# A change to a kernel

A Trainium2 kernel in Tile. Each change is traced through the code before it is run; then its result is given, and at the end why.

## The inputs

From the reference program:

~~~python
D_MODEL = 1024
BATCH = 1
SEQ = 1024
DEPTH = 1
BRANCH_WIDTH = D_MODEL
N_BRANCHES = 3
CHUNK = 128
GMLP_GROUPS = 8
GMLP_GROUP_DIM = BRANCH_WIDTH // GMLP_GROUPS
CONV_WIDTH = 31
XATTN_HEADS = 4
XATTN_HEAD_DIM = BRANCH_WIDTH // XATTN_HEADS
MEM_LEN = 256
OFF_A_U = 0
OFF_A_V = OFF_A_U + BRANCH_WIDTH
OFF_A_G = OFF_A_V + BRANCH_WIDTH
OFF_B_A = OFF_A_G + BRANCH_WIDTH
OFF_B_B = OFF_B_A + BRANCH_WIDTH
OFF_B_G = OFF_B_B + BRANCH_WIDTH
OFF_C_Q = OFF_B_G + BRANCH_WIDTH
OFF_C_G = OFF_C_Q + BRANCH_WIDTH
OFF_MERGE = OFF_C_G + BRANCH_WIDTH
N_IN = OFF_MERGE + N_BRANCHES * D_MODEL
RMS_EPS = 1e-6
LN_EPS = 1e-5
kernel_name = "hybrid_gmlp_conformer_xattn_gated_merge"
_first_inputs = setup_inputs
_narrow_inputs = setup_inputs
~~~

The reference program's inputs, by name, type and shape:

~~~text
x: float32 [1, 1024, 1024]
mem: float32 [1, 256, 1024]
norm_g: float32 [1, 1024]
mem_norm_g: float32 [1, 1024]
w_in: float32 [1, 1024, 11264]
gmlp_ln_g: float32 [1, 1024]
gmlp_ln_b: float32 [1, 1024]
w_s: float32 [1, 8, 128, 128]
b_s: float32 [1, 8, 128]
conv_w: float32 [1, 31, 1024]
conv_b: float32 [1, 1024]
conv_ln_g: float32 [1, 1024]
conv_ln_b: float32 [1, 1024]
w_kv: float32 [1, 1024, 2048]
w_branch: float32 [1, 3, 1024, 1024]
w_out: float32 [1, 1024, 1024]
final_norm_g: float32 [1024]
~~~

## The kernel

This version passes the check below. Parts that the changes do not touch are left out, as marked.

~~~python
from contextlib import ExitStack
import concourse.bass as bass
import concourse.tile as tile
from concourse import mybir
from concourse.masks import make_identity
from concourse._compat import with_exitstack
F32 = mybir.dt.float32
F32R = mybir.dt.float32r
AF = mybir.ActivationFunctionType
ALU = mybir.AluOpType
AX = mybir.AxisListType
PSUM = bass.MemoryType.PSUM
DRAM = bass.MemoryType.DRAM
P = 128
D = 1024
S = 1024
KT = D // P
TT = S // P
H = 512
M = 256
MT = M // P
HEADS = 4
HD = 256
TAPS = 31
PAD = TAPS - 1
RMS_EPS = 1e-6
LN_EPS = 1e-5
BLK_U, BLK_V, BLK_GA, BLK_BA, BLK_BB, BLK_GB, BLK_Q, BLK_GC, BLK_M0 = range(9)
(COL_NORM, COL_MEMN, COL_CLG, COL_CLB, COL_CB, COL_LNG, COL_LNB) = range(0, 56, 8)
# ... lines 30 to 36 stand in the diff
    wpool = ctx.enter_context(tc.tile_pool(name="wpool", bufs=2))
    slots = ctx.enter_context(tc.tile_pool(name="slots", bufs=NSLOT))
    small = ctx.enter_context(tc.tile_pool(name="small", bufs=2))
    dram = ctx.enter_context(tc.tile_pool(name="dram", bufs=1, space=DRAM))
    ps1 = ExitStack()
    bank1 = ps1.enter_context(tc.tile_pool(name="bank1", bufs=8, space=PSUM))
    uid = [0]
    def nm(s):
        uid[0] += 1
        return f"{s}_{uid[0]}"
    def slot(dt=F32, shape=(P, 1024), s="s"):
        return slots.tile(list(shape), dt, tag="slot", name=nm(s))
    def op(shape=(P, 2, H), s="op"):
        return wpool.tile(list(shape), F32R, tag="op", name=nm(s), bufs=NOP)
    def half(s="u"):
        return wpool.tile([P, H], F32, tag="half", name=nm(s), bufs=NHALF)
    def bank(s="b"):
        return bank1.tile([P, H], F32, tag="b", name=nm(s))
    def f(ap):
        return ap.bitcast(F32)
    def split(src, hi, lo):
        A.copy(hi, src)
        V.tensor_tensor(lo, src, f(hi), ALU.subtract)
    def keep(ins):
        tc.keep_in_program_order(ins)
    def raw_load(src, pin=False):
        raw = wpool.tile([P, 1024], F32, tag="raw", name=nm("raw"), bufs=NRAW)
        ins = nc.sync.dma_start(out=raw, in_=src)
        if pin:
            keep(ins)
        return raw
    def wchunk(src, raw=None):
        hi, lo = op((P, 1024), "whi"), op((P, 1024), "wlo")
        split(raw_load(src) if raw is None else raw, hi, lo)
        return hi, lo
    def flat(ps):
        return ps.rearrange("p a b -> p (a b)")
    def rsqrt(a, w):
        s = small.tile([P, w], F32, tag=f"rs_s{w}", name=nm("rs_s"))
        y = small.tile([P, w], F32, tag=f"rs_y{w}", name=nm("rs_y"))
        t = small.tile([P, w], F32, tag=f"rs_t{w}", name=nm("rs_t"))
        A.activation(out=s, in_=a, func=AF.Sqrt)
        V.reciprocal(out=y, in_=s)
        V.tensor_tensor(t, y, y, ALU.mult)
        V.tensor_tensor(t, t, a, ALU.mult)
# ... lines 82 to 102 stand in the diff
        else:
            sq = slot(shape=(P, w), s="sq")
            A.activation(out=sq, in_=src, func=AF.Square)
            V.tensor_tensor(acc_tile, acc_tile, sq, ALU.add)
    def store(dst, src):
        G.dma_start(out=dst, in_=src)
    def load(src, dt=F32, shape=(P, 1024), s="ld", eng=None):
        t = slot(dt, shape, s)
        (eng or (nc.sync if dt == F32 else G)).dma_start(out=t, in_=src)
        return t
    def spill(s, dt=F32, shape=(P, S)):
# ... lines 114 to 159 stand in the diff
    def k_out(e, ps):
        hd, e2 = divmod(e, 2)
        if e2 == 0:
            kks[hd] = slot(F32R, (P, 2, 2, M), "k")
        kk = kks[hd]
        tmp = half("kt")
        V.tensor_tensor(tmp[:, :M], ps[:, :M], mrb, ALU.mult)
        split(tmp[:, :M], kk[:, 0, e2, :], kk[:, 1, e2, :])
        if e2 == 1:
            store(kdram[hd], f(kks.pop(hd)))
    late = []
    xg = [None] * KT
    def x_gain(k):
        v = xr[k][:, :H]
        xg[k] = slot(F32R, (P, 2, H), "xg")
# ... lines 175 to 208 stand in the diff
        V.scalar_tensor_tensor(out=v, in0=v, scalar=c1(COL_NORM, k), in1=rb[:, c * H:(c + 1) * H],
                               op0=ALU.mult, op1=ALU.mult)
# ... lines 211 to 230 stand in the diff
                    k = 2 * c + kk2
                    ws = slice(kk2 * H, (kk2 + 1) * H)
# ... lines 233 to 239 stand in the diff
            tmp = half("vt")
            A.activation(out=tmp, in_=pst[m], func=AF.Copy, scale=mr[:, m:m + 1])
            for hh in range(2):
                hs = slice(hh * HD, (hh + 1) * HD)
                split(tmp[:, hs], vv[hh][:, 0, m, :], vv[hh][:, 1, m, :])
        for hh in range(2):
            store(vdram[hf * 2 + hh], f(vv[hh]))
    T1, T2, T3, T4 = [], [], [], []
    def combine(k):
        b11, b12 = xr[k][:, :H], xr[k][:, H:]
        b21, b22 = xr[k + 4][:, :H], xr[k + 4][:, H:]
        t1, t2 = half("t1"), half("t2")
        for lst, o, x0, x1 in ((T1, t1, b12, b11), (T2, t2, b22, t1), (T3, b12, b22, b12), (T4, b21, b21, t2)):
            V.tensor_tensor(o, x0, x1, ALU.subtract)
            q = slot(F32R, (P, 2, H), "T")
            split(o, q[:, 0, :], q[:, 1, :])
            lst.append(q)
    nx = 0
    vadram = spill("vad", shape=(TT, P, D))
    for th in range(2):
        va = [slot(s="va") for _ in range(4)]
        for ch in range(2):
            pst = [bank() for _ in range(4)]
            for c in range(4):
                hi, lo = wchunk(None, raw_load(wv[ch * 4 + c], True))
                for t in range(4):
                    ts_ = slice(t * P, (t + 1) * P)
                    for kk2 in range(2):
                        k = 2 * c + kk2
                        q = B[k // 4][1][k % 4] if th else xg[k]
                        ws = slice(kk2 * H, (kk2 + 1) * H)
                        for j, (a, w) in enumerate(((0, hi), (1, hi), (0, lo))):
                            T.matmul(pst[t], q[:, a, ts_], w[:, ws], start=(k == 0 and j == 0),
                                     stop=(k == KT - 1 and j == 2))
# ... lines 274 to 284 stand in the diff
                elif i % 2 == 0:
                    x_norm(i // 2, 0)
                    x_norm(i // 2 + 4, 0)
                else:
                    combine(i // 2)
            for t in range(4):
                A.activation(out=va[t][:, ch * H:(ch + 1) * H], in_=pst[t], func=AF.Gelu_apprx_tanh,
                             scale=1.0 if th else xrs[:, t:t + 1])
        mv = small.tile([P, 4, 2], F32, tag="mv", name=nm("mv"))
        for t in range(4):
            st = small.tile([P, 2, 6], F32, tag="st", name=nm("st"))
            for hf in range(2):
                V.bn_stats(out=st[:, hf, :], in_=va[t][:, hf * H:(hf + 1) * H])
            V.bn_aggr(out=mv[:, t, :], in_=st)
        va_a = small.tile([P, 4], F32, tag="vaa", name=nm("va_a"))
        V.tensor_scalar(va_a, mv[:, :, 1], LN_EPS, None, ALU.add)
        vr = rsqrt(va_a, 4)
        vm = small.tile([P, 4], F32, tag="vam", name=nm("va_m"))
        V.scalar_tensor_tensor(out=vm, in0=mv[:, :, 0], scalar=-1.0, in1=vr, op0=ALU.mult, op1=ALU.mult)
        for t in range(4):
            A.activation(out=va[t], in_=va[t], func=AF.Identity, scale=vr[:, t:t + 1], bias=vm[:, t:t + 1])
            store(vadram[th * 4 + t], va[t])
    pend = []
    def prod(ps, w, m, start, stop):
        for k in range(4):
            ks = slice(k * P, (k + 1) * P)
            for j, (a, b) in enumerate(((0, 0), (0, 1), (1, 0))):
                T.matmul(ps, w[:, a, ks], m[k][:, b, :], start=(start and k == 0 and j == 0),
                         stop=(stop and k == 3 and j == 2), skip_group_check=not start)
    def operand(src):
# ... lines 315 to 321 stand in the diff
        V.tensor_tensor(s1, a21, a22, ALU.add)
        V.tensor_tensor(s2, s1, a11, ALU.subtract)
        o11 = operand(a11)
        x, z = bank("x"), bank("z")
        prod(x, o11, B[0][0], True, True)
        p1 = half("p1")
# ... lines 328 to 339 stand in the diff
        prod(x, os2, T2, False, True)
        u2 = half("u2")
        A.copy(u2, x)
        os1 = operand(s1)
        y = bank("y")
        prod(y, os1, T1, True, True)
        os3 = operand(s3)
# ... lines 347 to 352 stand in the diff
        def fin1():
            prod(x, o22, T4, False, True)
        def fin2():
            prod(y, os4, B[1][1], False, True)
            V.tensor_tensor(ca[:, H:], y, u2, ALU.add)
            consume(ca, cb, x)
        pend.extend((fin1, fin2))
    def apply(func):
        def go(ca, cb, x):
            A.activation(out=ca, in_=ca, func=func)
            A.activation(out=cb[:, :H], in_=x, func=func)
            A.activation(out=cb[:, H:], in_=cb[:, H:], func=func)
        return go
    def finish(ca, cb, x):
        A.copy(cb[:, :H], x)
    def kept(fn, then):
        def go(ca, cb, x):
            fn(ca, cb, x)
            then(ca, cb)
        return go
    todo = []
    def pump(n):
        while n and todo:
            try:
                next(todo[0])
                n -= 1
            except StopIteration:
                todo.pop(0)
    cdram = [spill("cd") for _ in range(KT)]
    csum = slot(s="csum")
    def conv(e, g):
        cw = COL_CW + e * TAPS
        a = slot(s="conv") if e else csum
        V.tensor_scalar(a, g, col[:, cw + PAD:cw + PAD + 1], c1(COL_CB, e), ALU.mult, ALU.add)
        yield
        for j in range(PAD):
            n = S - PAD + j
            V.scalar_tensor_tensor(out=a[:, PAD - j:], in0=g[:, :n], scalar=col[:, cw + j:cw + j + 1],
                                   in1=a[:, PAD - j:], op0=ALU.mult, op1=ALU.add)
            yield
        store(cdram[e], a)
        if e:
            V.tensor_tensor(csum, csum, a, ALU.add)
            yield
    def to_dram(dst):
        def go(p):
            def then(ca, cb):
# ... lines 400 to 407 left out
    held = {}
    def hold(key):
        def then(ca, cb):
            held[key] = (ca, cb)
        return then
    def glu(p):
        def then(ca, cb):
# ... lines 415 to 422 left out
        keep(nc.sync.dma_start(out=ws, in_=wst[:, 2 * p:2 * p + 2, :]))
        keep(nc.sync.dma_start(out=bsb.rearrange("p g t -> p (g t)"),
                               in_=bs[:, 2 * p * P:(2 * p + 2) * P].broadcast_to([P, 2 * P])))
        G.affine_select(out=ws, in_=ws, pattern=[[0, 2], [1, P]], compare_op=ALU.is_ge, fill=0.0, base=0,
                        channel_multiplier=-1)
# ... lines 428 to 430 left out
        ps = bank("ws")[:, :2 * P]
# ... lines 432 to 435 left out
    def hold_u(p):
        def then(ca, cb):
# ... lines 438 to 445 left out
    def ugate(p):
        def then(ca, cb):
            ws, bsb = gate.pop(p)
            for i, (c, u) in enumerate(zip((ca, cb), held.pop("u"))):
                V.tensor_tensor(c, c, u, ALU.mult)
                g = 2 * p + i
                va = vas.pop(g, None) or va_load(g)
                for hf in range(2):
                    ps = bank("sp")
                    for t in range(4):
                        T.matmul(ps[:, t * P:(t + 1) * P], va[:, 4 * hf + t, :], ws[:, i, :], start=True, stop=True)
                    ps4 = ps.rearrange("p (a b) -> p a b", b=P)
                    V.scalar_tensor_tensor(out=ps4, in0=ps4, scalar=c1(COL_LNG, g),
                                           in1=bsb[:, i:i + 1, :].broadcast_to([P, 4, P]),
                                           op0=ALU.mult, op1=ALU.add)
                    hs = slice(hf * H, (hf + 1) * H)
                    V.tensor_tensor(c[:, hs], c[:, hs], ps, ALU.mult)
            to_dram(udram)(p)(ca, cb)
        return then
    SUMB = {"1": (0,), "2": (2,), "6": (0, 4, 6), "5": (4, 6), "7": (0, 4), "4": (6,), "3": (0, 2, 4, 6)}
    SUMO = {"1": (0,), "2": (2,), "6": (0, 4, 6), "5": (0, 4), "7": (4, 6), "4": (0, 2, 4, 6), "3": (6,)}
    sdram = {(w, i, j): [dram.tile([P, 2 * H], F32, name=nm("sw")) for _ in range(2)]
             for w in range(2) for i in SUMB for j in range(2)}
    unstored = []
    def flush():
        while unstored:
            store(*unstored.pop(0))
    def wsum(w, i, j):
        t = slot(F32R, s="ws")
        for n, b in enumerate((SUMB, SUMO)[w][i]):
            src = (wb1, wo)[w][b + j]
            if n:
                G.dma_start(out=f(t), in_=src, accum_op=ALU.add)
            else:
                nc.sync.dma_start(out=f(t), in_=src)
                flush()
            yield
        hi = slot(F32R, s="wsh")
        split(f(t), hi, t)
        unstored.extend(((sdram[w, i, j][0], f(hi)), (sdram[w, i, j][1], f(t))))
        yield
    sums = [wsum(w, i, j) for w in range(2) for i in SUMB for j in range(2)]
    def spump(n):
        while n and sums:
            try:
                next(sums[0])
                n -= 1
            except StopIteration:
# ... lines 494 to 499 stand in the diff
        for i, (blk, fn, then) in enumerate((
            (BLK_BB, sig, hold("b")),
            (BLK_BA, finish, glu(p)),
            (BLK_U, gelu, hold_u(p)),
            (BLK_GA, silu, ugate(p)),
            (BLK_GC, silu, to_dram(sgcdram)(p)),
            (BLK_GB, silu, to_dram(sgbdram)(p)),
            (BLK_Q, finish, to_dram(qdram)(p)),
            (BLK_M0, sig, to_dram(gdram[0])(p)),
# ... lines 509 to 525 stand in the diff
    order = [(n, d) for n in (0, 2) for d in range(KT)]
    raws = []
    def fetch(upto):
        for i in range(len(raws), min(upto, len(order))):
            raws.append(raw_load(wbr[order[i][0] // 2, order[i][1]], True))
    def weights(n, d):
# ... lines 532 to 550 stand in the diff
    psum = ctx.enter_context(tc.tile_pool(name="psum", bufs=4, space=PSUM))
    def acc(shape=(P, 2, H)):
        return psum.tile(list(shape), F32, tag="acc", name=nm("acc"))
    def misc():
        return acc()[:, 0, :]
    def proj(n, d, xhi, xlo, between=None):
        hi, lo = ready.pop((n, d), None) or weights(n, d)
        fetch(order.index((n, d)) + 1 + NFETCH)
        ps = acc()
        for k in range(KT):
            if k == 4 and between:
                between()
            ks = slice(k * P, (k + 1) * P)
            for j, (w, m) in enumerate(((hi, xhi), (hi, xlo), (lo, xhi))):
                for hf in range(2):
                    T.matmul(ps[:, hf, :], w[:, ks], m[k][:, hf * H:(hf + 1) * H],
                             start=(k == 0 and j == 0), stop=(k == KT - 1 and j == 2))
        return flat(ps)
    def merge(n, d, between=None):
        g = load(gdram[n][d], s="gate")
        ps = proj(n, d, bhi, blo, between)
        V.tensor_tensor(g, ps, g, ALU.mult)
# ... lines 573 to 575 left out
    def tokens(src, hd, tb, s):
        t = slot(shape=(P, 2, H), s=s)
        for d in range(2):
            nc.sync.dma_start(out=t[:, d, :], in_=src[2 * hd + d][:, tb * H:(tb + 1) * H])
        return t
    def att_q(n):
# ... lines 582 to 585 left out
        for d in range(2):
            qf = wpool.tile([P, H], F32, tag="sum", name=nm("qf"), bufs=NSUM)
            nc.sync.dma_start(out=qf, in_=qdram[2 * hd + d][:, tb * H:(tb + 1) * H])
            split(qf, qh[:, d, :], ql[:, d, :])
        unit[n] = (qh, ql)
    def att_softmax(n):
        q = unit.pop(n)
        kk = kv[n // 2][0]
        ps = acc((P, 4, M))
        for i in range(4):
            for d in range(2):
                for j, (a, b) in enumerate(((0, 0), (1, 0), (0, 1))):
# ... lines 598 to 600 left out
        V.tensor_reduce(out=nmx, in_=ps, axis=AX.X, op=ALU.max)
# ... lines 602 to 604 left out
        for i in range(4):
            A.activation(out=ex[:, i, :], in_=ps[:, i, :], func=AF.Exp, bias=nmx[:, i:i + 1], scale=1.0 / 16.0,
                         accum_out=sm[:, i:i + 1])
        rc = small.tile([P, 4], F32, tag="rc", name=nm("rc"))
        V.reciprocal(out=rc, in_=sm)
# ... lines 610 to 612 left out
    def att_probs(n):
        ex = unit.pop(n)
        ps = acc((P, MT, H))
        for m in range(MT):
            for i in range(4):
                T.transpose(ps[:, m, i * P:(i + 1) * P], ex[:, i, m * P:(m + 1) * P], ident)
        hi = slot(F32R, (P, MT, H), "phi")
        lo = slot(F32R, (P, MT, H), "plo")
        split(ps, hi, lo)
        unit[n] = (hi, lo)
    def att_out(n):
        hd, tb = divmod(n, 2)
        p2 = unit.pop(n)
        vv = kv[hd][1]
        sg = tokens(sgcdram, hd, tb, "sgc")
        ps = acc()
        for d in range(2):
            for m in range(MT):
                for j, (a, b) in enumerate(((0, 0), (0, 1), (1, 0))):
                    T.matmul(ps[:, d, :], vv[:, a, m, d * P:(d + 1) * P], p2[b][:, m, :],
                             start=(m == 0 and j == 0), stop=(m == MT - 1 and j == 2))
        V.tensor_tensor(sg, ps, sg, ALU.mult)
# ... lines 635 to 640 left out
    def events(i):
        for n, at in enumerate(ATT):
# ... lines 643 to 646 left out
        for n, at in enumerate(ATT):
# ... lines 648 to 651 left out
    for e in range(NPRE, KT):
        branch_tile(e, load(udram[e], s="bra"))
        if e == EQ:
            att_q(0)
    merged = [None] * KT
    for d in range(KT):
        merged[d] = merge(0, d, lambda: events(2 * d))
# ... lines 659 to 664 stand in the diff
        if 2 * (e // 2) < NSPILL:
            branch_tile(e, load(brcdram[e], s="brc"))
        else:
            bhi[e] = slot(F32R, s="bhi")
            blo[e] = slot(F32R, s="blo")
            for tb in range(2):
                hs = slice(tb * H, (tb + 1) * H)
                split(unit[2 * (e // 2) + tb][:, e % 2, :], bhi[e][:, hs], blo[e][:, hs])
    cm = []
# ... lines 674 to 680 stand in the diff
    def normed(e):
        V.scalar_tensor_tensor(out=cm[e], in0=cm[e], scalar=c1(COL_CLG, e), in1=crb, op0=ALU.mult, op1=ALU.mult)
        A.activation(out=cm[e], in_=cm[e], func=AF.Silu, bias=c1(COL_CLB, e))
        sg = load(sgbdram[e], s="sgb", eng=G)
        V.tensor_tensor(cm[e], cm[e], sg, ALU.mult)
    for d in range(KT):
        g = merge(2, d, conv_rstd if d == 4 else None)
# ... lines 688 to 704 stand in the diff
                normed(e)
    def swload(w, i, tag):
        r = []
        for j in range(2):
            hl = []
            for v in range(2):
                t = op((P, 1024), "sw") if tag else slot(F32R, s="sw")
                keep(nc.sync.dma_start(out=f(t), in_=sdram[w, i, j][v]))
                hl.append(t)
            r += [(hl[0][:, k * H:(k + 1) * H], hl[1][:, k * H:(k + 1) * H]) for k in range(2)]
        return r
    def top(v, neg=False):
        q = slot(F32R, (P, 2, H), "q")
        if neg:
            A.mul(q[:, 0, :], v, -1.0)
            V.scalar_tensor_tensor(out=q[:, 1, :], in0=v, scalar=-1.0, in1=f(q[:, 0, :]), op0=ALU.mult,
                                   op1=ALU.subtract)
        else:
            split(v, q[:, 0, :], q[:, 1, :])
        return q[:, 0, :], q[:, 1, :]
    def top2(v):
        hi = wpool.tile([P, H], F32R, tag="sum", name=nm("bhi"), bufs=NSUM)
# ... lines 727 to 739 stand in the diff
            g = slot(shape=(P, 2, H), s="gate")
            for v in range(2):
                nc.sync.dma_start(out=g[:, v, :], in_=gdram[1][4 * r + 2 * j + v][:, c * H:(c + 1) * H])
            t += [g[:, 0, :], g[:, 1, :]]
        return t
    def copies(ps, mk):
        r = [mk() for _ in range(4)]
        for o, v in zip(r, ps):
            A.copy(o, v)
        return r
    def blend(r, c, ps, add, o):
        g = gates(r, c)
        for t in range(4):
            v = ps[t]
            if add:
                V.tensor_tensor(add[t], v, add[t], ALU.add)
                v = add[t]
            V.tensor_tensor(g[t], v, g[t], ALU.mult)
# ... lines 758 to 764 left out
    pxy = [acc() for _ in range(4)]
    px, py = [[pxy[2 * i + j][:, v, :] for j in range(2) for v in range(2)] for i in range(2)]
    oprod(px, sw1, o11, True)
    o21 = [top(v) for v in b21]
    t1 = [slot(shape=(P, 2, H), s="t1") for _ in range(2)]
# ... lines 770 to 772 left out
    p1 = [wpool.tile([P, 1024], F32, tag="raw", name=nm("p1"), bufs=NRAW) for _ in range(2)]
    p1 = copies(px, lambda it=iter(range(4)): (lambda k: p1[k // 2][:, (k % 2) * H:(k % 2 + 1) * H])(next(it)))
    oprod(py, sw2, o21, True)
# ... lines 776 to 779 left out
    blend(0, 0, py, p1, ALU.add)
    oprod(px, sw6, o6, False)
    sw5 = swload(0, "5", False)
    o5 = [top(v, True) for v in t1]
    u2 = copies(px, lambda: wpool.tile([P, H], F32, tag="sum", name=nm("u2"), bufs=NSUM))
    oprod(py, sw5, o5, True)
# ... lines 786 to 789 left out
    oprod(px, sw7, o7, False)
    sw4 = swload(0, "4", False)
    for k in range(4):
        V.tensor_tensor(b21[k], b11[k], b21[k], ALU.add)
    o4 = [top(v, True) for v in b21]
    u3 = copies(px, lambda: half("u3"))
    blend(1, 1, py, u3, ALU.subtract)
    oprod(px, sw4, o4, False)
# ... lines 798 to 801 left out
    oprod(py, sw3, o3, False)
    wn = swload(1, "2", False)
    blend(0, 1, py, u2, ALU.add)
    gf = merged
    def gop(v):
        o = op()
        split(v, o[:, 0, :], o[:, 1, :])
        return o[:, 0, :], o[:, 1, :]
    def gop2(v):
        hi = wpool.tile([P, H], F32R, tag="sum", name=nm("ahi"), bufs=NSUM)
        lo = wpool.tile([P, H], F32R, tag="half", name=nm("alo"), bufs=NHALF)
        split(v, hi, lo)
        return hi, lo
    def quad(r, c):
        return [gf[4 * r + k][:, c * H:(c + 1) * H] for k in range(4)]
    def sums4(dst, x0, x1, o=ALU.subtract):
# ... lines 818 to 852 stand in the diff
    o, w = [gop2(v) for v in a12], wn
    wn = swload(1, "6", False)
    yload(0)
    fg = load(fng.broadcast_to([P, D]), s="fg")
    s1 = [slot(shape=(P, 2, H), s="s1") for _ in range(2)]
    s1 = [s1[k // 2][:, k % 2, :] for k in range(4)]
# ... lines 859 to 861 left out
    yadd(0, 0, px)
    oprod(py, o, w, True)
    o, w = [gop(v) for v in a11], wn
    wn = swload(1, "5", False)
    yadd(0, 0, py, 1)
    oprod(px, o, w, False)
    o, w = [gop2(v) for v in s1], wn
    wn = swload(1, "7", False)
    yadd(0, 1, px, 0, ALU.subtract)
    oprod(py, o, w, True)
# ... lines 872 to 874 left out
    yadd(1, 1, py)
    oprod(px, o, w, False)
    o, w = [gop2(v) for v in a22], wn
    wn = swload(1, "3", False)
    yadd(1, 1, px, 1, ALU.subtract)
    oprod(px, o, w, False)
# ... lines 881 to 895 stand in the diff
NPRE = 3
NRDY = 2
NFETCH = 3
NSLOT = 39
NRAW = 3
NOP = 6
# ... lines 902 to 907 stand in the diff
    n = w.shape[1] // P
    return np.ascontiguousarray(w.reshape(KT, P, n, P).transpose(2, 1, 0, 3)).reshape(n, P, KT * P)
def _pack_t(w):
    import numpy as np
    return np.ascontiguousarray(w.reshape(4, 2, P, 2, H).transpose(3, 0, 2, 1, 4)).reshape(8, P, 2 * H)
def _col(v):
    return v.reshape(KT, P).T
def kernel(**inputs):
# ... lines 916 to 920 left out
    mem = i["mem"][0]
    w_in = i["w_in"][0]
    w_kv = i["w_kv"][0]
    conv_w = i["conv_w"][0]
    cw = conv_w.T.reshape(KT, P, TAPS).transpose(1, 0, 2).reshape(P, KT * TAPS)
    vecs = [_col(i[n][0]) for n in ("norm_g", "mem_norm_g", "conv_ln_g", "conv_ln_b", "conv_b", "gmlp_ln_g", "gmlp_ln_b")]
    arrays = {
        "in_xt": x.T.reshape(KT, P, S),
        "in_x": x,
# ... lines 930 to 937 stand in the diff
        "in_wst": i["w_s"][0].transpose(2, 0, 1),
        "in_bs": i["b_s"][0].reshape(1, D),
        "in_cols": np.concatenate(vecs + [cw], axis=1),
        "in_fng": i["final_norm_g"].reshape(1, D),
    }
# ... lines 943 to 945 left out
    out = nc.dram_tensor("out_0", (S, D), F32, kind="ExternalOutput").ap()
    with tile.TileContext(nc) as tc:
        trunk(tc, *args, out)
    r = run_bass_kernel_spmd(nc, [arrays], core_ids=[0])
    return r.results[0]["out_0"].reshape(1, S, D)
~~~

## The check

Each version is built for the chip and then run in the instruction-level simulator with its race detector on. The run must end, and the outputs must be finite and agree with the reference within bounds. A version can fail by a data race, a semaphore race, a deadlock, NaN or inf, wrong values, a read of memory that it has not written, or a refusal by the build. The simulator fills memory that was never written with NaN and refuses most reads of bytes that still belong to an earlier tile. Tile gives a tile its slot at its first write; tiles of one tag take their slots in the order in which the code first writes them, while other ready work may be reordered; a deadlock over slots is found when the kernel is built.

## Change 1, to the kernel above

~~~diff
--- before.py
+++ after.py
@@ -30,7 +30,7 @@
 COL_CW = 56
 NCOL = COL_CW + KT * TAPS
 @with_exitstack
-def trunk(ctx, tc, xt, x, memt, wf, wv, wkf, wkv, wbr, wb1, wo, wst, bs, cols, fng, out):
+def trunk(ctx, tc, xt, x, memt, wf, wv, wkf, wkv, mem, wbr, wb1, wo, wst, bs, cols, fng, out):
     nc = tc.nc
     V, A, G, T = nc.vector, nc.scalar, nc.gpsimd, nc.tensor
     const = ctx.enter_context(tc.tile_pool(name="const", bufs=1))
@@ -82,21 +82,32 @@
         V.tensor_scalar(t, t, -0.5, 1.5, ALU.mult, ALU.add)
         V.tensor_tensor(y, y, t, ALU.mult)
         return y
-    def mean_rsqrt(ssum, n, eps, ps):
-        for i in range(n):
-            T.matmul(ps[:, i:i + 1], ssum[:, i * P:(i + 1) * P], ones[:, 0:1], start=True, stop=True)
+    def mean_rsqrt(ss, n, eps):
         a = small.tile([P, n], F32, tag=f"ms{n}", name=nm("ms"))
-        V.tensor_scalar(a, ps[:, :n], 1.0 / D, eps, ALU.mult, ALU.add)
+        V.tensor_scalar(a, ss, 1.0 / D, eps, ALU.mult, ALU.add)
         return rsqrt(a, n)
-    def spread(r, n, dst, mk):
+    def diagonals(r, n):
+        rh = small.tile([P, n], F32R, tag=f"rh{n}", name=nm("rh"))
+        rl = small.tile([P, n], F32R, tag=f"rl{n}", name=nm("rl"))
+        split(r, rh, rl)
+        groups = []
         for i0 in range(0, n, 4):
             w = min(4, n - i0)
+            dg = wpool.tile([P, 2, 4, P], F32R, tag="op", name=nm("dg"), bufs=NOP)
+            for j, v in enumerate((rh, rl)):
+                V.tensor_tensor(dg[:, j, :w, :], ident[:, None, :].broadcast_to([P, w, P]),
+                                f(v)[:, i0:i0 + w, None].broadcast_to([P, w, P]), ALU.mult)
+            groups.append((i0, w, dg))
+        return groups
+    def spread(groups, dst, mk):
+        for i0, w, dg in groups:
             ps = mk()
-            for i in range(w):
-                dg = small.tile([P, P], F32, tag="dg", name=nm("dg"), bufs=4)
-                V.tensor_scalar(dg, ident, r[:, i0 + i:i0 + i + 1], None, ALU.mult)
-                T.matmul(ps[:, i * P:(i + 1) * P], ones, dg, start=True, stop=True)
+            for j in range(2):
+                T.matmul(ps[:, :w * P], onesr, dg[:, j, :w, :].rearrange("p a b -> p (a b)"), start=(j == 0),
+                         stop=(j == 1))
             A.copy(dst[:, i0 * P:(i0 + w) * P], ps[:, :w * P])
+    def square(src, dst):
+        A.activation(out=src, in_=src, func=AF.Square, accum_out=dst)
     def sumsq(src, acc_tile, first, w):
         if first:
             A.activation(out=acc_tile, in_=src, func=AF.Square)
@@ -114,46 +125,54 @@
         return dram.tile(list(shape), dt, name=nm(s))
     ones = const.tile([P, P], F32, name="ones")
     G.memset(ones, 1.0)
-    onesd = const.tile([P, P], F32, name="onesd")
-    G.memset(onesd, 1.0 / D)
+    onesd = const.tile([P, P], F32R, name="onesd")
+    onesr = const.tile([P, P], F32R, name="onesr")
     ident = const.tile([P, P], F32, name="ident")
     make_identity(nc, ident)
     col = const.tile([P, NCOL], F32, name="col")
     A.dma_start(out=col, in_=cols)
     def c1(base, k):
         return col[:, base + k:base + k + 1]
-    ahead = []
-    def kv_ahead(n):
-        i = len(ahead)
-        while i < min(n, 2 * KT):
-            t = slot(s="kvraw")
-            keep(nc.sync.dma_start(out=t, in_=wkf[i] if i < KT else wkv[i - KT]))
-            ahead.append(t)
-            i += 1
-    ahead.append(slot(s="kvraw"))
     mraw = [slot(shape=(P, 4, M), s="mraw") for _ in range(2)]
-    keep(nc.sync.dma_start(out=ahead[0][:, :H], in_=wkf[0][:, :H]))
-    keep(nc.sync.dma_start(out=mraw[0][:, :2, :], in_=memt[0][:, :2, :]))
-    keep(nc.sync.dma_start(out=mraw[0][:, 2:, :], in_=memt[0][:, 2:, :]))
-    keep(nc.sync.dma_start(out=ahead[0][:, H:], in_=wkf[0][:, H:]))
-    keep(nc.sync.dma_start(out=mraw[1], in_=memt[1]))
-    kv_ahead(2)
+    kraw = [slot(s="kvraw") for _ in range(KT)]
     xr = [None] * KT
+    def sload(dst, src):
+        keep(nc.sync.dma_start(out=dst, in_=src))
+    def kload(i, v=slice(0, 2 * H)):
+        sload(kraw[i][:, v], wkf[i][:, v])
+    def mload(j):
+        v = slice(2 * (j % 2), 2 * (j % 2) + 2)
+        sload(mraw[j // 2][:, v, :], memt[j // 2][:, v, :])
     def x_load(k):
         xr[k] = slot(s="xr")
-        keep(nc.sync.dma_start(out=xr[k], in_=xt[k]))
+        sload(xr[k], xt[k])
+    kload(0, slice(0, H))
+    mload(0)
+    kload(0, slice(H, 2 * H))
+    for j in range(1, 4):
+        mload(j)
+        kload(j)
+    mtok = [slot(s="mtok") for _ in range(MT)]
+    kload(4)
+    for t in range(MT):
+        sload(mtok[t], mem[t * P:(t + 1) * P, :])
+    warm = bank("warm")
+    for _ in range(NWARM):
+        T.matmul(warm[:, :P], ones, ones, start=True, stop=True)
+    A.copy(onesr, ones)
+    A.mul(onesd, ones, 1.0 / D)
     mhi2 = [slot(F32R, (P, 4, M), "mhi") for _ in range(2)]
     mlo2 = [slot(F32R, (P, 4, M), "mlo") for _ in range(2)]
     mhi = [mhi2[k // 4][:, k % 4, :] for k in range(KT)]
     mlo = [mlo2[k // 4][:, k % 4, :] for k in range(KT)]
-    for k in range(KT):
+    def mem_gain(k):
         src = mraw[k // 4][:, k % 4, :]
         A.activation(out=mhi[k], in_=src, func=AF.Copy, scale=c1(COL_MEMN, k))
         V.scalar_tensor_tensor(out=mlo[k], in0=src, scalar=c1(COL_MEMN, k), in1=f(mhi[k]),
                                op0=ALU.mult, op1=ALU.subtract)
     mrb = const.tile([P, M], F32, name="mrb")
-    xsum = slot(s="xsum")
-    kv_ahead(3)
+    mss = small.tile([P, MT], F32, tag="mss", name="mss", bufs=1)
+    xss = small.tile([P, TT], F32, tag="xss", name="xss", bufs=1)
     kdram = [spill("kd", F32, (P, 2, 2, M)) for _ in range(HEADS)]
     vdram = [spill("vd", F32, (P, 2, MT, HD)) for _ in range(HEADS)]
     kks = {}
@@ -175,34 +194,55 @@
         A.activation(out=xg[k][:, 0, :], in_=v, func=AF.Copy, scale=c1(COL_NORM, k))
         V.scalar_tensor_tensor(out=xg[k][:, 1, :], in0=v, scalar=c1(COL_NORM, k), in1=f(xg[k][:, 0, :]),
                                op0=ALU.mult, op1=ALU.subtract)
-    for e in range(KT):
-        kv_ahead(e + NAHEAD)
-        x_load(e)
-        if e:
-            hi, lo = wchunk(None, ahead[e])
-        else:
-            hi, lo = op((P, 1024), "whi"), op((P, 1024), "wlo")
-            for v in (slice(0, H), slice(H, 2 * H)):
-                split(ahead[0][:, v], hi[:, v], lo[:, v])
-        ps = bank()
-        for k in range(KT):
-            ks = slice(k * P, (k + 1) * P)
-            for j, (w, m) in enumerate(((hi, mhi), (hi, mlo), (lo, mhi))):
-                T.matmul(ps[:, :M], w[:, ks], m[k], start=(k == 0 and j == 0), stop=(k == KT - 1 and j == 2))
-        late.append((e, ps))
-        if e == 0:
-            msum = slot(s="msum")[:, :M]
-            for k in range(KT):
-                sumsq(mraw[k // 4][:, k % 4, :], msum, k == 0, M)
-        if e == E0:
-            mr = mean_rsqrt(msum, MT, RMS_EPS, bank())
-        if e == E1:
-            spread(mr, MT, mrb, bank)
-        if e >= E1:
-            while late:
-                k_out(*late.pop(0))
-        if e >= XLAG:
-            x_gain(e - XLAG)
+    vraw = [None] * KT
+    def v_load(i):
+        if i < KT:
+            vraw[i] = slot(s="kvraw")
+            sload(vraw[i], wkv[i])
+    for g in range(2):
+        pst = [bank() for _ in range(4)]
+        for j in range(4):
+            i = 4 * g + j
+            if i == 0:
+                hi, lo = op((P, 1024), "whi"), op((P, 1024), "wlo")
+                for kk2 in range(2):
+                    v = slice(kk2 * H, (kk2 + 1) * H)
+                    split(kraw[0][:, v], hi[:, v], lo[:, v])
+                    mem_gain(kk2)
+            else:
+                hi, lo = wchunk(None, kraw[i])
+                if g == 0:
+                    mem_gain(2 * j)
+                    mem_gain(2 * j + 1)
+            for kk2 in range(2):
+                k = 2 * j + kk2
+                for e in range(4):
+                    ks = slice(kk2 * H + e * P, kk2 * H + (e + 1) * P)
+                    for n, (w, m) in enumerate(((hi, mhi), (hi, mlo), (lo, mhi))):
+                        T.matmul(pst[e][:, :M], w[:, ks], m[k], start=(k == 0 and n == 0),
+                                 stop=(k == KT - 1 and n == 2))
+            if i < 3:
+                kload(5 + i)
+            x_load(i)
+            if i >= 5:
+                v_load(i - 5)
+            if i == 3:
+                for t in range(MT):
+                    square(mtok[t], mss[:, t:t + 1])
+                mr = mean_rsqrt(mss, MT, RMS_EPS)
+                mdg = diagonals(mr, MT)
+            if i == 5:
+                spread(mdg, mrb, bank)
+            if i >= 4:
+                x_gain(i - 4)
+            if i >= 6:
+                for _ in range(2):
+                    k_out(*late.pop(0))
+        if g == 0:
+            k3 = half("k3")
+            A.copy(k3[:, :M], pst[3][:, :M])
+            pst[3] = k3
+        late.extend((4 * g + e, pst[e]) for e in range(4))
     B = [[[None] * 4 for _ in range(2)] for _ in range(2)]
     def x_norm(k, c):
         v = xr[k][:, c * H:(c + 1) * H]
@@ -211,20 +251,24 @@
         q = slot(F32R, (P, 2, H), "B")
         split(v, q[:, 0, :], q[:, 1, :])
         B[k // 4][c][k % 4] = q
-    nsq = 0
+    xtok = {}
+    def xt_load(t):
+        xtok[t] = slot(s="xtok")
+        sload(xtok[t], x[t * P:(t + 1) * P, :])
     def squares(n):
-        nonlocal nsq
-        for k in range(nsq, min(nsq + n, KT)):
-            sumsq(xr[k], xsum, k == 0, S)
-            nsq = k + 1
+        for _ in range(n):
+            t = min(xtok)
+            square(xtok.pop(t), xss[:, t:t + 1])
+            if t + NRAW < TT:
+                xt_load(t + NRAW)
     for hf in range(2):
         pst = [bank() for _ in range(MT)]
         for c in range(4):
-            kv_ahead(KT + hf * 4 + c + NAHEAD)
-            hi, lo = wchunk(None, ahead[KT + hf * 4 + c])
             i = hf * 4 + c
-            if i < XLAG:
-                x_gain(KT - XLAG + i)
+            hi, lo = wchunk(None, vraw[i])
+            v_load(i + 3)
+            if i < 4:
+                x_gain(4 + i)
             for m in range(MT):
                 ms = slice(m * P, (m + 1) * P)
                 for kk2 in range(2):
@@ -233,7 +277,13 @@
                     for j, (a, w) in enumerate(((mhi, hi), (mlo, hi), (mhi, lo))):
                         T.matmul(pst[m], a[k][:, ms], w[:, ws], start=(k == 0 and j == 0),
                                  stop=(k == KT - 1 and j == 2))
-            if i >= SQ0:
+            if i < 2:
+                for _ in range(2):
+                    k_out(*late.pop(0))
+            if i == 1:
+                for t in range(NRAW):
+                    xt_load(t)
+            if i >= 3:
                 squares(1)
         vv = [slot(F32R, (P, 2, MT, HD), "v") for _ in range(2)]
         for m in range(MT):
@@ -274,11 +324,13 @@
                 i = ch * 4 + c
                 if th == 0:
                     if i == 0:
-                        squares(KT)
-                        xrs = mean_rsqrt(xsum, TT, RMS_EPS, bank())
+                        squares(3)
+                        xrs = mean_rsqrt(xss, TT, RMS_EPS)
+                        xdg = diagonals(xrs, TT)
+                    elif i == 1:
                         rb = slot(s="rb")
-                        spread(xrs, TT, rb, bank)
-                    else:
+                        spread(xdg, rb, bank)
+                    if i >= 1:
                         for _ in range(2 if i == 7 else 1):
                             x_norm(nx, 1)
                             nx += 1
@@ -315,7 +367,7 @@
         o = op()
         split(src, o[:, 0, :], o[:, 1, :])
         return o
-    def pair(blk, p, consume):
+    def pair(blk, p, consume, last=False):
         r0, r1 = raw_load(wf[blk, 2 * p]), raw_load(wf[blk, 2 * p + 1])
         a11, a12, a21, a22 = r0[:, :H], r0[:, H:], r1[:, :H], r1[:, H:]
         s1, s2, s3, s4 = [wpool.tile([P, H], F32, tag="sum", name=nm("sum"), bufs=NSUM) for _ in range(4)]
@@ -328,12 +380,15 @@
         A.copy(p1, x)
         if pend:
             pend.pop(0)()
-        o12 = operand(a12)
+        ca, cb = slot(s="ca"), slot(s="cb")
+        def second():
+            o12 = operand(a12)
+            prod(z, o12, B[1][0], True, True)
+            V.tensor_tensor(ca[:, :H], z, p1, ALU.add)
         V.tensor_tensor(s3, a11, a21, ALU.subtract)
         V.tensor_tensor(s4, a12, s2, ALU.subtract)
-        prod(z, o12, B[1][0], True, True)
-        ca, cb = slot(s="ca"), slot(s="cb")
-        V.tensor_tensor(ca[:, :H], z, p1, ALU.add)
+        if not last:
+            second()
         if pend:
             pend.pop(0)()
         os2 = operand(s2)
@@ -347,6 +402,8 @@
         prod(x, os3, T3, False, True)
         u3 = half("u3")
         A.copy(u3, x)
+        if last:
+            second()
         V.tensor_tensor(cb[:, H:], y, u3, ALU.add)
         o22 = operand(a22)
         os4 = operand(s4)
@@ -494,6 +551,11 @@
                 sums.pop(0)
                 if not sums:
                     flush()
+    bhi, blo = [None] * KT, [None] * KT
+    def branch_tile(e, val):
+        bhi[e] = slot(F32R, s="bhi")
+        blo[e] = slot(F32R, s="blo")
+        split(val, bhi[e], blo[e])
     bra = {}
     sig, silu, gelu = apply(AF.Sigmoid), apply(AF.Silu), apply(AF.Gelu_apprx_tanh)
     for p in range(4):
@@ -509,17 +571,20 @@
             (BLK_M0 + 2, sig, to_dram(gdram[2])(p)),
             (BLK_M0 + 1, sig, to_dram(gdram[1])(p)),
         )):
-            if p == 3 and i == 9:
+            if p == 3 and i == 8:
                 for e in range(NPRE):
                     bra[e] = load(udram[e], s="bra")
             if i == 2:
                 spatial_load(p)
             spump(1)
-            pair(blk, p, kept(fn, then))
+            if (p, i) == (3, 9):
+                for e in range(NPRE):
+                    branch_tile(e, bra[e])
+            pair(blk, p, kept(fn, then), (p, i) == (3, 9))
             if i == 3:
                 for g in range(2 * p, 2 * p + NVA):
                     vas[g] = va_load(g)
-            pump(PUMP[i])
+            pump(PUMP[i] if (p, i) != (3, 8) else 1)
             spump(SPUMP)
     spump(10 ** 6)
     ready = {}
@@ -532,19 +597,12 @@
         i = order.index((n, d))
         fetch(i + 1)
         return wchunk(None, raws[i])
-    bhi, blo = [None] * KT, [None] * KT
-    def branch_tile(e, val):
-        bhi[e] = slot(F32R, s="bhi")
-        blo[e] = slot(F32R, s="blo")
-        split(val, bhi[e], blo[e])
     kv = {}
     def kv_load(hd):
         kv[hd] = (load(kdram[hd], F32R, (P, 2, 2, M), "k"), load(vdram[hd], F32R, (P, 2, MT, HD), "v"))
     for d in range(NRDY):
         ready[0, d] = weights(0, d)
     pend.pop(0)()
-    for e in range(NPRE):
-        branch_tile(e, bra[e])
     kv_load(0)
     pend.pop(0)()
     ps1.close()
@@ -659,6 +717,13 @@
         events(2 * d + 1)
         pump(PUMPA)
     pump(10 ** 6)
+    csr = wchunk(None, csum)
+    def tokmean(v):
+        ps = acc()
+        for hf in range(2):
+            for j in range(2):
+                T.matmul(ps[:, hf, :], onesd, v[j][:, hf * H:(hf + 1) * H], start=(j == 0), stop=(j == 1))
+        return ps
     for d in range(NRDY):
         ready[2, d] = weights(2, d)
     for e in range(KT):
@@ -674,7 +739,18 @@
     csq = crb = crs = None
     def conv_rstd():
         nonlocal crs
-        crs = mean_rsqrt(csq, TT, LN_EPS, misc())
+        ps = flat(tokmean(wchunk(None, csq)))
+        a, s, y = slot(s="ca"), slot(s="cs"), slot(s="crb")
+        for hf in range(2):
+            v = slice(hf * H, (hf + 1) * H)
+            V.tensor_scalar(a[:, v], ps[:, v], LN_EPS, None, ALU.add)
+            A.activation(out=s[:, v], in_=a[:, v], func=AF.Sqrt)
+            V.reciprocal(out=y[:, v], in_=s[:, v])
+            V.tensor_tensor(s[:, v], y[:, v], y[:, v], ALU.mult)
+            V.tensor_tensor(s[:, v], s[:, v], a[:, v], ALU.mult)
+            V.tensor_scalar(s[:, v], s[:, v], -0.5, 1.5, ALU.mult, ALU.add)
+            V.tensor_tensor(y[:, v], y[:, v], s[:, v], ALU.mult)
+        crs = y
     def center(e):
         V.tensor_tensor(cm[e], cm[e], csum, ALU.subtract)
         sumsq(cm[e], csq, e == 0, S)
@@ -688,17 +764,13 @@
         V.tensor_tensor(merged[d], merged[d], g, ALU.add)
         if d == 0:
             cm = [load(cdram[e], s="cm", eng=G) for e in range(KT)]
-            ps = acc()
-            for hf in range(2):
-                T.matmul(ps[:, hf, :], onesd, csum[:, hf * H:(hf + 1) * H], start=True, stop=True)
-            A.copy(csum, flat(ps))
+            A.copy(csum, flat(tokmean(csr)))
             csq = slot(s="csq")
         if d < 4:
             center(2 * d)
             center(2 * d + 1)
         if d == 4:
-            crb = slot(s="crb")
-            spread(crs, TT, crb, misc)
+            crb = crs
             normed(0)
         elif d > 4:
             for e in range(3 * d - 14, min(3 * d - 11, KT)):
@@ -727,13 +799,14 @@
         lo = wpool.tile([P, H], F32R, tag="half", name=nm("blo"), bufs=NHALF)
         split(v, hi, lo)
         return hi, lo
-    def oprod(ps, a, w, start):
+    def oprod(ps, a, w, start, fine=None):
         for t in range(4):
             ts_ = slice(t * P, (t + 1) * P)
-            for k in range(4):
-                for j, (i, n) in enumerate(((0, 0), (1, 0), (0, 1))):
-                    T.matmul(ps[t], a[k][i][:, ts_], w[k][n], start=(start and k == 0 and j == 0),
-                             stop=(k == 3 and j == 2), skip_group_check=not start)
+            for v in ((slice(0, M), slice(M, H)) if t == fine else (slice(0, H),)):
+                for k in range(4):
+                    for j, (i, n) in enumerate(((0, 0), (1, 0), (0, 1))):
+                        T.matmul(ps[t][:, v], a[k][i][:, ts_], w[k][n][:, v], start=(start and k == 0 and j == 0),
+                                 stop=(k == 3 and j == 2), skip_group_check=not start)
     def gates(r, c):
         t = []
         for j in range(2):
@@ -818,35 +891,48 @@
         for d, u, v in zip(dst, x0, x1):
             V.tensor_tensor(d, u, v, o)
     ys = [None] * TT
-    fs = small.tile([P, TT, 2], F32, tag="fs", name="fs", bufs=1)
+    fs = small.tile([P, TT, 3], F32, tag="fs", name="fs", bufs=1)
+    fa = small.tile([P, TT, 2], F32, tag="fa", name="fa", bufs=1)
+    fr = small.tile([P, TT, 4], F32, tag="fr", name="fr", bufs=1)
     def yload(r):
         for t in range(4 * r, 4 * r + 4):
             ys[t] = slot(s="y")
             keep(nc.sync.dma_start(out=ys[t], in_=x[t * P:(t + 1) * P, :]))
     def yadd(r, c, ps, last=0, o=ALU.add):
-        cs = slice(c * H, (c + 1) * H)
         for t in range(4):
-            i = 4 * r + t
-            v = ys[i][:, cs]
-            V.tensor_tensor(v, v, ps[t], o)
-            if last:
-                sq = wpool.tile([P, 1024], F32, tag="raw", name=nm("fsq"), bufs=NRAW)
-                A.activation(out=sq[:, :H], in_=v, func=AF.Square, accum_out=fs[:, i, c:c + 1])
-                V.tensor_tensor(v, v, fg[:, cs], ALU.mult)
-            if last == 2:
-                a = small.tile([P, 1], F32, tag="fa", name=nm("fa"))
-                V.tensor_tensor(a, fs[:, i, 0:1], fs[:, i, 1:2], ALU.add)
-                V.tensor_scalar(a, a, 1.0 / D, RMS_EPS, ALU.mult, ALU.add)
-                rr = rsqrt(a, 1)
-                rows = slice(i * P, (i + 1) * P)
-                if i == 3:
-                    A.activation(out=ys[i][:, H:], in_=ys[i][:, H:], func=AF.Copy, scale=rr)
-                    A.dma_start(out=out[rows, H:], in_=ys[i][:, H:])
-                    V.tensor_scalar(ys[i][:, :H], ys[i][:, :H], rr, None, ALU.mult)
-                    nc.sync.dma_start(out=out[rows, :H], in_=ys[i][:, :H])
-                else:
-                    A.activation(out=ys[i], in_=ys[i], func=AF.Copy, scale=rr)
-                    nc.sync.dma_start(out=out[rows, :], in_=ys[i])
+            ypart(4 * r + t, c, c * H, (c + 1) * H, ps[t], last, o=o)
+            if last == 2 and t:
+                yend(4 * r + t - 1)
+        if last == 2:
+            yend(4 * r + 3)
+    def ypart(i, c, x0, x1, p, last, n=0, o=ALU.add):
+        v = ys[i][:, x0:x1]
+        V.tensor_tensor(v, v, p, o)
+        if last:
+            q = c + n
+            sq = wpool.tile([P, 1024], F32, tag="raw", name=nm("fsq"), bufs=NRAW)
+            A.activation(out=sq[:, :x1 - x0], in_=v, func=AF.Square, accum_out=fs[:, i, q:q + 1])
+            V.tensor_tensor(v, v, fg[:, x0:x1], ALU.mult)
+            if last == 1:
+                V.tensor_scalar(fa[:, i, 0:1], fs[:, i, q:q + 1], 1.0 / D, RMS_EPS, ALU.mult, ALU.add)
+            else:
+                d = fa[:, i, 1:2] if last == 2 else fa[:, i, 0:1]
+                V.tensor_scalar(d, fs[:, i, q:q + 1], 1.0 / D, fa[:, i, 0:1], ALU.mult, ALU.add)
+    def yend(i):
+        m, s, y, t, rr = fa[:, i, 1:2], *[fr[:, i, j:j + 1] for j in range(4)]
+        A.activation(out=s, in_=m, func=AF.Sqrt)
+        V.reciprocal(out=y, in_=s)
+        V.scalar_tensor_tensor(out=t, in0=y, scalar=m, in1=y, op0=ALU.mult, op1=ALU.mult)
+        V.tensor_scalar(t, t, -0.5, 1.5, ALU.mult, ALU.add)
+        V.tensor_tensor(rr, y, t, ALU.mult)
+        rows = slice(i * P, (i + 1) * P)
+        w = {3: 640, 2: 640, 1: 640}.get(i, 0)
+        v = ys[i]
+        if w:
+            V.tensor_scalar(v[:, :w], v[:, :w], rr, None, ALU.mult)
+            nc.sync.dma_start(out=out[rows, :w], in_=v[:, :w])
+        A.activation(out=v[:, w:], in_=v[:, w:], func=AF.Copy, scale=rr)
+        (A if i == 3 else nc.sync).dma_start(out=out[rows, w:], in_=v[:, w:])
     a11, a12, a21, a22 = quad(0, 0), quad(1, 0), quad(0, 1), quad(1, 1)
     o = [gop(v) for v in a11]
     oprod(px, o, w, True)
@@ -881,15 +967,17 @@
     sums4(a12, a12, a11, ALU.add)
     o, w = [gop(v) for v in a12], wn
     yadd(1, 0, px, 2)
-    oprod(py, o, w, False)
-    yadd(0, 1, py, 2)
+    oprod(py, o, w, False, 3)
+    for t in range(3):
+        ypart(t, 1, H, 2 * H, py[t], 2)
+        if t:
+            yend(t - 1)
+    ypart(3, 1, H, H + M, py[3][:, :M], 3)
+    yend(2)
+    ypart(3, 1, H + M, 2 * H, py[3][:, M:], 2, 1)
+    yend(3)
 SPUMP = 2
 NVA = 2
-SQ0 = 8
-E0 = 2
-E1 = 4
-XLAG = 4
-NAHEAD = 5
 NSPILL = 2
 ATT = (1, 3, 5, 7, 9, 11, 12, 13)
 EQ = 7
@@ -902,6 +990,7 @@
 NSUM = 4
 NHALF = 4
 PUMPA = 8
+NWARM = 10
 PUMP = (6, 4, 6, 3, 6, 8, 6, 6, 5, 7)
 def _pack_f(w):
     import numpy as np
@@ -930,8 +1019,9 @@
         "in_memt": mem.T.reshape(2, 4, P, M).transpose(0, 2, 1, 3),
         "in_wf": _pack_f(w_in).reshape(11, KT, P, KT * P),
         "in_wv": _pack_t(w_in[:, D:2 * D]),
-        "in_wkf": _pack_f(w_kv[:, :D]),
+        "in_wkf": _pack_f(w_kv[:, :D]).reshape(2, 4, P, 4, 2, P).transpose(0, 3, 2, 4, 1, 5).reshape(KT, P, KT * P),
         "in_wkv": _pack_t(w_kv[:, D:]),
+        "in_mem": mem,
         "in_wbr": np.stack([_pack_f(i["w_branch"][0][n]) for n in (0, 2)]),
         "in_wb1": _pack_t(i["w_branch"][0][1]),
         "in_wo": _pack_t(i["w_out"][0]),
~~~

### Trace

1. Hunks in order.
 - `trunk` gains `mem` between `wkv` and `wbr`.
 - `mean_rsqrt` takes [P, n] sums. `diagonals` is new (tags `rh{n}`, `rl{n}`, `op`), `spread` takes groups, and `square` is new.
 - Constants: `onesd` becomes F32R and `onesr` is added. Loads become `kload`, `mload`, `mtok`, followed by a `warm` bank.
 - K projection: two groups of four banks, with `wkf` repacked on the host.
 - V phase and norm phase: `xtok` squares replace `sumsq`; `spread` moves one trip later.
 - `pair` gains `last`; `branch_tile` and the `bra` loads move earlier; one pump shrinks.
 - Conv norm: `tokmean`, and `conv_rstd` over full rows.
 - Tail: `oprod(fine)`, `ypart`, `yend`, tiles `fs`, `fa`, `fr`.

2. Arguments and layout. `"in_mem"` sits after `in_wkv` and before `in_wbr`, matching the signature. Packed `wkf` is [e, p, k*P+c]. `reshape(2, 4, P, 4, 2, P)` names g, e, p, j, kk2, c, and the transpose gives g, j, p, kk2, e, c. Chunk `4*g+j` therefore has column kk2*512+e*128+c, exactly `ks`, with k = 2j+kk2. Trip i=0 uses k=0,1; i=3 uses k=6,7; i=4 restarts at k=0 for e=4..7. `mem_gain` makes k=0,1 at i=0 and 2j, 2j+1 after that; `mload(j)` fills those same rows. These bytes are written before use.

3. PSUM banks in the K loop: does 8 suffice? `warm` goes first and has no later accessor, so it is released. g=0 holds four. `A.copy(k3[:, :M], pst[3][:, :M])` frees one, leaving three. g=1 takes four, making 7, and `spread(mdg, mrb, bank)` at i=5 is the eighth. `k_out` pops e=0,1 at i=6 and e=2,3 at i=7, after `mrb` is written. The V phase has four late banks plus two of its own, and pops all four by i=1. Each accumulation owns its bank, so the Trainium skill's PSUM page, where a first matmul clears flags over the whole bank, does no damage here.

4. Is the token statistic laid out correctly? `square(mtok[t], mss[:, t:t+1])` sums 1024 columns of token t*128+p into partition p. `mr[:, m:m+1]` later scales the same tokens. `diagonals` writes dg[p, j, i, q] = ident[p,q]*r[p,i] in hi and lo parts; all-ones times dg yields r[q,i] on every partition, in column i*128+q. With w=2 the slice `dg[:, j, :w, :]` is still 256 adjacent elements, and w=4 gives 512, one bank. `onesr` is copied from `ones` beforehand. Both matmul operands are F32R.

5. `xss`: V trip i=1 loads tokens 0..2. Trips 3..7 square t=0..4 and load 3..7. `squares(3)` then does 5, 6, 7, whose `t + NRAW < TT` is false. All eight columns exist before `mean_rsqrt(xss, TT, RMS_EPS)`. At i=1 `rb` is filled before `x_norm(nx, 1)`; seven trips, the last doubled, give eight. `v_load` covers 0..2 in the K loop and i+3 after that. The `op` tag at i=0..1 holds two chunks and two diagonals, 6 of `NOP` = 6; i=2 reuses the first chunk after its matmuls.

6. `pair` with `last`: `second()` moves past the T3 product. Is `p1` still alive? Halves `p1`, `u2`, `u3` are live, plus the earlier pair's `u2` only until its `fin2`: at most three at once against `NHALF` = 4. `a12` is never overwritten. Bank `z` is now first written after `y`; at most five banks are live. Output ca[:, :H] still equals z + p1.

7. Slots around (3,8) and (3,9) are the tight place. B has 12, since `B[0][1]` is last read in the norm phase, T1..T4 have 16, `csum` 1. Conv steps: 57 are pumped per p against about 64 queued, so 20 carry into p=3. By the end of (3,7) 35 are pumped, so conv 6 is at 15 of 32. If glu's omitted lines leave each gated tile in a slot, g6, a6, g7 take 3. Pending ca and cb of (3,7) make 34. `bra[0]`, `bra[1]` and `bra[2]` make 37. With ca and cb of (3,8) the total is 39; `fin2` of (3,7) needs no slot, so that pair is released, and the total is 37. Then `bhi[0]` and `blo[0]` fit, `bra[0]` falls, `bhi[1]` is the 39th, and `blo[1]` must wait. Who frees a slot?

8. Follow that wait. The weight sums are finished (84 steps, three per pair). The first product of (3,9), `prod(x, o11, B[0][0], True, True)`, is the last use of four B slots. It needs `raw`, `op`, and one bank. Pair (3,8) gives back its raws after its operand splits. Its `fin1` and `fin2` still hold `o22`, `os4`, x and y, leaving room in `op` and in banks. The remaining conv 6 steps also need no slot. So B[0][0] is released, then ca and cb of (3,8) enter, `fin2` follows, and bhi/blo for three tiles proceed as each `bra` falls. In the last pair `second()`, and with it ca, comes after T2, T1 and T3 have been used, 16 slots released with B[0][0]. The chain ends with no cycle, given that blocked slot writes let other ready work pass. It does lean on work written later.

9. `branch_tile` inputs: `udram[0..2]` come from p=0,1, stored long before. `bhi, blo` are now created before first use and the later definition is gone.

10. Conv norm. `csr = wchunk(None, csum)` follows `pump(10 ** 6)`, so `csum` is complete. It holds two `op` tiles, and the two ready weights four: 6. `merge(2, 0)` uses the ready ones, then `tokmean(csr)` frees two before (2,2) asks. `csq` receives all eight centred tiles by d=3 and is read at d=4. Mean over partitions by 1/D (2^-10, exact) lands on every partition, so `crb = crs` has the row form `normed` reads. At d=4 slots are about 8 + 16 + 8 + gate + csq + 3 = 37, under 39.

11. Tail. `oprod(py, o, w, False, 3)` splits only t=3 by columns with `start` false, so nothing is cleared and both halves add. V reads py[3][:, :M] after all those matmuls are traced, and Tile serializes same-bank pairs of two engines within a tile. For r=0: c=0 with last=1 writes fa[i,0]; t<3 writes fa[i,1] from q=1; i=3 adds q=1 in place into fa[3,0], then q=2 into fa[3,1]; `fs` has width 3. For r=1: c=1 first (q=1), then c=0 with last=2 (q=0). `yend` for i=1..3 scales 0:640 on V and 640:1024 on A, stored separately; other rows go whole. Every m is written before `Sqrt`. The mix of an immediate and a pointer scalar is allowed by the Trainium skill's VectorE scalar-operand page.

12. Weighing. No missing writer, wrong index or bank overflow was found. Names removed (`xsum`, `ahead`, `XLAG`) have no printed reader; omitted lines cannot be judged. The riskiest new access is `bra[e] = load(udram[e], s="bra")` one pair earlier, against 39 slots. It is closed by `prod(x, o11, B[0][0], True, True)` of the last pair, which frees four slots without needing one. The forecast is a pass, with a slot deadlock as the main remaining doubt.

Verdict before the run: it passes the check (chance of passing: 80 in 100).

### Result

The version passed the check. It also gave the right result on a Trainium2 chip.

## Why change 1 passed

A near version deadlocked:

~~~text
DeadlockException: Deadlock detected!
Tile b_61_369 (needed by I-370, InstMatmult from kernel.py::106) is waiting for a slot of tag 'b' of pool 'bank1' (bufs=8); all of that tag's slots are held by b_26_135, b_27_136, b_28_137, b_29_138, b_49_300, b_50_301, b_51_302, b_52_303.
If the tiles on a line above must be live at the same time, raise bufs= for their tag or give some of them another tag.
  line 1033, in kernel: with tile.TileContext(nc) as tc:
~~~

From that version to this one:

~~~diff
--- before.py
+++ after.py
@@ -239,4 +239,8 @@
                 for _ in range(2):
                     k_out(*late.pop(0))
+        if g == 0:
+            k3 = half("k3")
+            A.copy(k3[:, :M], pst[3][:, :M])
+            pst[3] = k3
         late.extend((4 * g + e, pst[e]) for e in range(4))
     B = [[[None] * 4 for _ in range(2)] for _ in range(2)]
~~~

The change keeps four K-projection banks open per group, and the tightest point is `if i == 5: spread(mdg, mrb, bank)` in the second group. With the first group's four banks still in `late` and the second group's four open, all eight of `bank1` are taken.

They cannot be freed earlier. `k_out` multiplies each of them by `mrb`, `mrb` is filled only by `spread`, and `spread` needs a bank of its own.

`A.copy(k3[:, :M], pst[3][:, :M])` with `pst[3] = k3` moves the fourth result to a `half` tile. Three plus four banks are then held and `spread` takes the eighth. `k_out` reads `ps[:, :M]`, so an SBUF tile serves it equally.

The near version lacks exactly those lines. Its message lists `b_26_135` to `b_29_138` and `b_49_300` to `b_52_303` as the holders, and a matmul at `kernel.py::106`, which is the one in `spread`, waiting for `b_61_369`. The mapping of holders to the two groups follows from the code.

The deciding rule comes from the message: a tile waits while all slots of its tag are held (`bufs=8`). The version passed the check and gave the right result on the chip.

The trace in hindsight. Step 3 decided it: it counts seven banks plus `spread` as the eighth and names the `k3` copy, the line the near version lacks. Step 12 ranked the 39 slots as riskier.

Step 7 is false in two counts of conv steps. "20 carry into p=3": `glu(p)` first runs inside pair i=2, so p=0 pumps 47, not 57, and 30 carry over. "35 are pumped": `PUMP[0]` to `PUMP[7]` sum to 45. The two errors cancel; 15 of 32 stands.

Step 7 rests on omitted `glu` lines, and step 8 on the check's statement that other ready work may be reordered, read as passing a blocked write. The result settles that no slot cycle exists, not the exact occupancy.

To carry over. When a loop is reordered to keep several PSUM accumulators open, add every bank awaiting a later consumer to the open group and to any helper that asks for a bank meanwhile. Check whether that helper produces what the waiting consumers need.
